# Expert stage: up-projection moved to plain fp32 matmuls on staged weights, with a six-slot weight ring

A Trainium2 kernel in raw Bass, reviewed for correctness before it was run.

## The reference

~~~python
import jax, jax.numpy as jnp
from jax import lax
import numpy as np
D_MODEL = 1024
BATCH = 1
SEQ = 1024
DEPTH = 1
DEC_BATCH = 1
DEC_SEQ = 64
PAST_LEN = 1024
CHUNK = 64
NORM_EPS = 1e-6
LOG_FLOOR = 1e-30
HG_HEADS = 4
HG_DK = 128
HG_DV = 128
HG_KW = HG_HEADS * HG_DK
HG_W = HG_HEADS * HG_DV
GLA_HEADS = 4
GLA_DK = 64
GLA_DV = 128
GLA_KW = GLA_HEADS * GLA_DK
GLA_W = GLA_HEADS * GLA_DV
GLA_GATE_RANK = 16
GLA_GATE_NORM = 16.0
IN_SPLITS = (HG_KW, HG_KW, HG_W, HG_W, GLA_KW, GLA_KW, GLA_W, GLA_W, GLA_GATE_RANK, D_MODEL, D_MODEL)
IN_COLS = sum(IN_SPLITS)
N_GROUPS = 4
EXPERTS_PER_GROUP = 8
N_EXPERTS = N_GROUPS * EXPERTS_PER_GROUP
TOPK_IN_GROUP = 2
D_EXPERT = 512
MOE_BLOCK = 128
kernel_name = 'hybrid_hgrn2_gla_hmoe_stream_step'
def rms_norm(x, g):
    xf = x.astype(jnp.float32)
    y = xf * lax.rsqrt(jnp.mean(xf * xf, axis=-1, keepdims=True) + NORM_EPS)
    return (y * g.astype(jnp.float32)).astype(x.dtype)
def gated_head_norm(o, g, gate):
    o = o.astype(jnp.float32)
    o = o * lax.rsqrt(jnp.mean(o * o, axis=-1, keepdims=True) + NORM_EPS) * g.astype(jnp.float32)
    return o * jax.nn.silu(gate.astype(jnp.float32))
def chunked_gated_linear_attention(q, k, v, log_a, s0):
    B, L, H, dk = q.shape
    dv = v.shape[-1]
    C = min(CHUNK, L)
    n = L // C
    def to_chunks(t):
        return t.astype(jnp.float32).reshape(B, n, C, H, t.shape[-1]).transpose(1, 0, 3, 2, 4)
    causal = jnp.tril(jnp.ones((C, C), dtype=bool))[:, :, None]
    causal_f = causal.astype(jnp.float32)
    def step(S, inp):
        qc, kc, vc, gc = inp
        b = jnp.cumsum(gc, axis=2)
        o_inter = jnp.einsum('bhtk,bhkv->bhtv', qc * jnp.exp(b), S)
        diff = b[:, :, :, None, :] - b[:, :, None, :, :]
        decay = jnp.exp(jnp.where(causal, diff, 0.0)) * causal_f
        scores = jnp.einsum('bhtk,bhsk,bhtsk->bhts', qc, kc, decay)
        o = o_inter + jnp.einsum('bhts,bhsv->bhtv', scores, vc)
        b_last = b[:, :, -1, :]
        S = jnp.exp(b_last)[..., None] * S + jnp.einsum(
            'bhsk,bhsv->bhkv', kc * jnp.exp(b_last[:, :, None, :] - b), vc)
        return S, o
    S, o = lax.scan(step, s0.astype(jnp.float32),
                    (to_chunks(q), to_chunks(k), to_chunks(v), to_chunks(log_a)))
    o = o.transpose(1, 0, 3, 2, 4).reshape(B, L, H, dv)
    return o, S
def token_mixer(h, s_hg, s_gla, lb, w_in, hg_onorm, w_gk2, b_gk, gla_onorm, w_br_a, w_br_b, w_out):
    B, L, _ = h.shape
    split_at = np.cumsum(IN_SPLITS)[:-1].tolist()
    hq, hf, hi, hog, gq, gk, gv, gog, glr, ga, gb = jnp.split(h @ w_in, split_at, axis=-1)
    def heads(t, n_h):
        return t.reshape(B, L, n_h, -1)
    z = heads(hf, HG_HEADS).astype(jnp.float32)
    lbh = lb.reshape(HG_HEADS, HG_DK)
    f = lbh + (1.0 - lbh) * jax.nn.sigmoid(z)
    log_f = jnp.log(jnp.maximum(f, LOG_FLOOR))
    k_hg = (1.0 - lbh) * jax.nn.sigmoid(-z)
    q_hg = jax.nn.silu(heads(hq, HG_HEADS).astype(jnp.float32)) * (HG_DK ** -0.5)
    o_hg, s_hg_new = chunked_gated_linear_attention(q_hg, k_hg, heads(hi, HG_HEADS), log_f, s_hg)
    o_hg = gated_head_norm(o_hg, hg_onorm, heads(hog, HG_HEADS)).reshape(B, L, HG_W).astype(h.dtype)
    log_g = jax.nn.log_sigmoid((glr @ w_gk2 + b_gk).astype(jnp.float32)) / GLA_GATE_NORM
    q_gla = heads(gq, GLA_HEADS).astype(jnp.float32) * (GLA_DK ** -0.5)
    o_gla, s_gla_new = chunked_gated_linear_attention(
        q_gla, heads(gk, GLA_HEADS), heads(gv, GLA_HEADS), heads(log_g, GLA_HEADS), s_gla)
    o_gla = gated_head_norm(o_gla, gla_onorm, heads(gog, GLA_HEADS)).reshape(B, L, GLA_W).astype(h.dtype)
    merged = jax.nn.sigmoid(ga) * (o_hg @ w_br_a) + jax.nn.sigmoid(gb) * (o_gla @ w_br_b)
    return merged @ w_out, s_hg_new.astype(s_hg.dtype), s_gla_new.astype(s_gla.dtype)
def routed_experts(xf, eid, wts, w_gate, w_up, w_down):
    T, D = xf.shape
    A = T * TOPK_IN_GROUP
    flat_e = eid.reshape(A).astype(jnp.int32)
    order = jnp.argsort(flat_e)
    sorted_e = flat_e[order]
    counts = jnp.zeros((N_EXPERTS,), jnp.int32).at[flat_e].add(1)
    starts = jnp.cumsum(counts) - counts
    padded = (counts + MOE_BLOCK - 1) // MOE_BLOCK * MOE_BLOCK
    pad_end = jnp.cumsum(padded)
    pad_start = pad_end - padded
    dest = pad_start[sorted_e] + jnp.arange(A, dtype=jnp.int32) - starts[sorted_e]
    n_blocks = -(-A // MOE_BLOCK) + N_EXPERTS
    buf = jnp.zeros((n_blocks * MOE_BLOCK, D), xf.dtype).at[dest].set(xf[order // TOPK_IN_GROUP])
    block_e = jnp.minimum(
        jnp.searchsorted(pad_end, jnp.arange(n_blocks, dtype=jnp.int32) * MOE_BLOCK, side='right'),
        N_EXPERTS - 1)
    def expert_block(args):
        xb, e = args
        return (jax.nn.silu(xb @ w_gate[e]) * (xb @ w_up[e])) @ w_down[e]
    yb = lax.map(expert_block, (buf.reshape(n_blocks, MOE_BLOCK, D), block_e)).reshape(-1, D)
    y_assign = jnp.zeros((A, D), yb.dtype).at[order].set(yb[dest])
    return jnp.einsum('tkd,tk->td', y_assign.reshape(T, TOPK_IN_GROUP, D), wts.astype(yb.dtype))
def hierarchical_moe(h, w_rg, b_rg, w_re, b_re, w_e_gate, w_e_up, w_e_down):
    B, L, D = h.shape
    xf = h.reshape(B * L, D)
    p_group = jax.nn.softmax((xf @ w_rg + b_rg).astype(jnp.float32), axis=-1)
    gp, gi = lax.top_k(p_group, 1)
    le = (xf @ w_re + b_re).astype(jnp.float32).reshape(-1, N_GROUPS, EXPERTS_PER_GROUP)
    le_sel = jnp.take_along_axis(le, gi[:, :, None], axis=1)[:, 0]
    ve, ie = lax.top_k(jax.nn.softmax(le_sel, axis=-1), TOPK_IN_GROUP)
    wts = gp * ve / jnp.sum(ve, axis=-1, keepdims=True)
    eid = gi * EXPERTS_PER_GROUP + ie
    y = routed_experts(xf, eid, wts, w_e_gate, w_e_up, w_e_down)
    return y.reshape(B, L, D).astype(h.dtype)
def run_trunk(x, c, s_hg_all, s_gla_all, lbs, w_ada, b_ada, norm_mix, norm_ffn, w_in, hg_onorm,
              w_gk2, b_gk, gla_onorm, w_br_a, w_br_b, w_out, w_rg, b_rg, w_re, b_re,
              w_e_gate, w_e_up, w_e_down, norm_final):
    new_hg, new_gla = [], []
    for l in range(DEPTH):
        mod = jax.nn.silu(c) @ w_ada[l] + b_ada[l]
        sh1, sc1, g1, sh2, sc2, g2 = jnp.split(mod[:, None, :], 6, axis=-1)
        h = rms_norm(x, norm_mix[l]) * (1.0 + sc1) + sh1
        m, s_hg, s_gla = token_mixer(h, s_hg_all[l], s_gla_all[l], lbs[l], w_in[l], hg_onorm[l],
                                     w_gk2[l], b_gk[l], gla_onorm[l], w_br_a[l], w_br_b[l], w_out[l])
        x = x + g1 * m
        h = rms_norm(x, norm_ffn[l]) * (1.0 + sc2) + sh2
        x = x + g2 * hierarchical_moe(h, w_rg[l], b_rg[l], w_re[l], b_re[l],
                                      w_e_gate[l], w_e_up[l], w_e_down[l])
        new_hg.append(s_hg)
        new_gla.append(s_gla)
    return rms_norm(x, norm_final), jnp.stack(new_hg), jnp.stack(new_gla)
def setup_inputs(seed: int = 0) -> dict:
    key = jax.random.key(seed)
    ks = jax.random.split(key, 32)
    f32 = jnp.float32
    def nrm(k, shape, scale):
        return jax.random.normal(k, shape, f32) * scale
    D = D_MODEL
    return {
        'x_prompt': nrm(ks[0], (BATCH, SEQ, D), 1.0),
        'x_sample': nrm(ks[1], (DEC_BATCH, DEC_SEQ, D), 1.0),
        'c_prompt': nrm(ks[2], (BATCH, D), 1.0),
        'c_sample': nrm(ks[3], (DEC_BATCH, D), 1.0),
        'state_hgrn': nrm(ks[4], (DEPTH, DEC_BATCH, HG_HEADS, HG_DK, HG_DV), 0.5),
        'state_gla': nrm(ks[5], (DEPTH, DEC_BATCH, GLA_HEADS, GLA_DK, GLA_DV), 2.0),
        'w_ada': nrm(ks[6], (DEPTH, D, 6 * D), 0.5 * D ** -0.5),
        'b_ada': nrm(ks[7], (DEPTH, 6 * D), 0.02),
        'norm_mix': 1.0 + nrm(ks[8], (DEPTH, D), 0.02),
        'norm_ffn': 1.0 + nrm(ks[9], (DEPTH, D), 0.02),
        'w_in': nrm(ks[10], (DEPTH, D, IN_COLS), D ** -0.5),
        'hg_lb': nrm(ks[11], (DEPTH, HG_KW), 0.5),
        'hg_onorm': 1.0 + nrm(ks[12], (DEPTH, HG_DV), 0.02),
        'w_gk2': nrm(ks[13], (DEPTH, GLA_GATE_RANK, GLA_KW), GLA_GATE_RANK ** -0.5),
        'b_gk': nrm(ks[14], (DEPTH, GLA_KW), 0.1),
        'gla_onorm': 1.0 + nrm(ks[15], (DEPTH, GLA_DV), 0.02),
        'w_br_a': nrm(ks[16], (DEPTH, HG_W, D), HG_W ** -0.5),
        'w_br_b': nrm(ks[17], (DEPTH, GLA_W, D), GLA_W ** -0.5),
        'w_out': nrm(ks[18], (DEPTH, D, D), D ** -0.5),
        'w_rg': nrm(ks[19], (DEPTH, D, N_GROUPS), D ** -0.5),
        'b_rg': nrm(ks[20], (DEPTH, N_GROUPS), 0.01),
        'w_re': nrm(ks[21], (DEPTH, D, N_EXPERTS), D ** -0.5),
        'b_re': nrm(ks[22], (DEPTH, N_EXPERTS), 0.01),
        'w_e_gate': nrm(ks[23], (DEPTH, N_EXPERTS, D, D_EXPERT), D ** -0.5),
        'w_e_up': nrm(ks[24], (DEPTH, N_EXPERTS, D, D_EXPERT), D ** -0.5),
        'w_e_down': nrm(ks[25], (DEPTH, N_EXPERTS, D_EXPERT, D), D_EXPERT ** -0.5),
        'norm_final': 1.0 + nrm(ks[26], (D,), 0.02),
    }
def reference(x_prompt, x_sample, c_prompt, c_sample, state_hgrn, state_gla, w_ada, b_ada, norm_mix,
              norm_ffn, w_in, hg_lb, hg_onorm, w_gk2, b_gk, gla_onorm, w_br_a, w_br_b, w_out, w_rg, b_rg,
              w_re, b_re, w_e_gate, w_e_up, w_e_down, norm_final):
    sm = jax.nn.softmax(hg_lb.astype(jnp.float32), axis=0)
    lbs = jnp.clip(jnp.cumsum(sm, axis=0) - sm[0], 0.0, 1.0)
    weights = (w_ada, b_ada, norm_mix, norm_ffn, w_in, hg_onorm, w_gk2, b_gk, gla_onorm, w_br_a, w_br_b,
               w_out, w_rg, b_rg, w_re, b_re, w_e_gate, w_e_up, w_e_down, norm_final)
    bp = x_prompt.shape[0]
    s_hg0 = jnp.zeros((DEPTH, bp, HG_HEADS, HG_DK, HG_DV), x_prompt.dtype)
    s_gla0 = jnp.zeros((DEPTH, bp, GLA_HEADS, GLA_DK, GLA_DV), x_prompt.dtype)
    y_prompt, hg_prompt, gla_prompt = run_trunk(x_prompt, c_prompt, s_hg0, s_gla0, lbs, *weights)
    y_sample, hg_sample, gla_sample = run_trunk(x_sample, c_sample, state_hgrn, state_gla, lbs, *weights)
    return (y_prompt, y_sample, hg_prompt, gla_prompt, hg_sample, gla_sample)
_drawn_inputs = setup_inputs
def setup_inputs(seed=0):
    import zlib
    import numpy as np
    out = dict(_drawn_inputs(seed))
    spreads = {}
    factors = {'state_hgrn': 8.0,
     'norm_ffn': 5.388,
     'hg_onorm': 8.0,
     'gla_onorm': 8.0,
     'b_rg': 8.0,
     'b_re': 8.0,
     'norm_final': 2.776}
    for name, (base, spread) in spreads.items():
        noise = np.random.default_rng([zlib.crc32(name.encode()), seed]).standard_normal(out[name].shape)
        drawn = base * np.exp(spread * noise) if base else spread * noise
        out[name] = __import__('jax').numpy.asarray(drawn.astype(out[name].dtype))
    for name, factor in factors.items():
        out[name] = (out[name] * factor).astype(out[name].dtype)
    return out
~~~

## The kernel before

This version passed the check below.

Parts that the change does not touch are left out, as marked.

~~~python
from contextlib import ExitStack
import numpy as np
import concourse.bass as bass
from concourse import mybir
F32 = mybir.dt.float32
F32R = mybir.dt.float32r
BF16 = mybir.dt.bfloat16
I32 = mybir.dt.int32
U32 = mybir.dt.uint32
ALU = mybir.AluOpType
ACT = mybir.ActivationFunctionType
AX = mybir.AxisListType
P = 128
D = 1024
KD = D // P
T_PROMPT = 1024
T_SAMPLE = 64
T = T_PROMPT + T_SAMPLE
NT = T_PROMPT // P
TILES = [(i * P, P) for i in range(NT)] + [(T_PROMPT, T_SAMPLE)]
COLS = [(0, 364), (364, 364), (728, 360)]
DV = 128
HG_HEADS, HG_DK = 4, 128
GLA_HEADS, GLA_DK, RANK = 4, 64, 16
IN_COLS = 5648
Q_HG, Z_HG, V_HG, G_HG, Q_GLA, K_GLA, V_GLA, G_GLA, LR, GATE_A, GATE_B = (
    0, 512, 1024, 1536, 2048, 2304, 2560, 3072, 3584, 3600, 4624)
EPS = 1e-6
LOG_FLOOR = float(np.log(np.float32(1e-30)))
HALVES = (64, 32, 16, 8, 4, 2, 1)
NL = len(HALVES)
START = 20
# ... lines 33 to 40 left out
class Stage:
# ... lines 42 to 48 left out
    def sb(self, name, shape, dtype=F32):
        return self.ctx.enter_context(self.nc.sbuf_tensor(f"{self.name}_{name}", shape, dtype))
    def psum(self, name, shape, dtype=F32):
        return self.ctx.enter_context(self.nc.psum_tensor(f"{self.name}_psum_{name}", shape, dtype))
    def sem(self, name):
        s = self.nc.alloc_semaphore(f"{self.name}_{name}")
        self.sems.append(s)
        return s
    def soft_sem(self, name):
        s = self.nc.alloc_semaphore(f"{self.name}_{name}")
# ... lines 59 to 74 left out
def condition(nc, a, mod_d, h_hi, h_lo, ident):
    AC = 512
    NA = 6 * D // AC
    FIRST = 2 * D // AC
# ... lines 79 to 285 left out
def mix_heads(nc, a, kind, h_hi, h_lo, ident, mix_d, gate_d, state_out, consts):
    HG = kind == "hg"
    SUB = 1 if HG else 2
    DK = P // SUB
    UNITS = (HG_HEADS if HG else GLA_HEADS // 2)
    NX = 2 if HG else 4
    SCALE = DK ** -0.5
# ... lines 293 to 300 left out
    NB = len(blocks)
    NC = len(COLS)
    def bank(e):
        return e % 2
    NS = (NT + 1) * SUB
# ... lines 306 to 308 left out
    with Stage(nc, kind) as s:
# ... lines 310 to 368 left out
        LG = 0 if HG else 1
        PB = NB + LG
        NG = SUB + NX
        NQ = 4 if HG else 0
        ND = 4 if HG else 3
        NDV = 3 if HG else 2
# ... lines 375 to 405 left out
        def _(pe):
# ... lines 407 to 416 left out
            with pe.Fori(0, UNITS) as it:
# ... lines 418 to 457 left out
                def outputs(j):
# ... lines 459 to 477 left out
                    nc.tensor.matmul(po, vt[:, :], sc[:, j % 2, 0:n], start=False, stop=True).then_inc(o_done, 1)
                    nc.tensor.matmul(p_u[ch, 0:DV], tok[0:n, i % 2, 0, ch], vt[0:n, :], start=True, stop=True).then_inc(u_done, 1)
                if not HG:
                    logits()
# ... lines 482 to 501 left out
        def keep_output(act, it, j):
# ... lines 503 to 505 left out
            act.wait_ge(o_out, landed(it * SUB))
            nc.scalar.activation(o[sub][:, t0:t0 + n], p_o[:, j % 2, 0:n], ACT.Copy).then_inc(o_kept, 1)
        @block.scalar
        def _(act):
            nc.scalar.preload_act_table_set("natural_log_exp_and_others")
            if not HG:
                for c, (c0, n) in enumerate(COLS):
                    act.wait_ge(lr_done, after(c + 1))
                    nc.scalar.activation(lr[:, c0:c0 + n], p_ms[0:RANK, 0:n], ACT.Copy).then_inc(lr_kept, 1)
            with act.Fori(0, UNITS) as it:
                def keep(pb, dst, func=ACT.Copy, **kw):
                    for c, (c0, n) in enumerate(COLS):
                        e = pb * NC + c
# ... lines 519 to 596 left out
                for j in range(NS):
                    i, sub = divmod(j, SUB)
                    t0, n = TILES[i]
                    if sub == 0:
                        act.wait_ge(tok_turned, after(it * (NT + 1) + i + 1))
                        act.wait_ge(u_done, after(it * NS + (i - 1) * SUB))
                        nc.scalar.activation(tok[0:n, i % 2, 0:1 + SUB, :], p_tok[0:n, 0:(1 + SUB) * P].rearrange("p (a c) -> p a c", c=P),
                                             ACT.Copy).then_inc(tok_kept, 1)
                    if j:
                        keep_output(act, it, j - 1)
# ... lines 607 to 636 left out
        def _(dve):
# ... lines 638 to 646 left out
            with dve.Fori(0, UNITS) as it:
                V = nc.vector
                if HG:
                    dve.wait_ge(decay_act, after(it * ND + 3))
                    V.scalar_tensor_tensor(out=t1[:, :], in0=k[:, :], scalar=0.0, in1=t1[:, :],
                                           op0=ALU.min, op1=ALU.subtract).then_inc(decay_dve, 1)
                    dve.wait_ge(decay_dve, after(it * NDV + 1))
                    dve.wait_ge(gate_out[0], landed(it * (NX // 2)))
                    V.tensor_scalar(t2[:, :], t1[:, :], LOG_FLOOR, None, ALU.max).then_inc(decay_dve, 1)
                    V.tensor_tensor(k[:, :], t1[:, :], k[:, :], ALU.subtract).then_inc(decay_dve, 1)
                    dve.wait_ge(decay_dve, after(it * NDV + 2))
                else:
                    dve.wait_ge(decay_act, after(it * ND + 3))
                    V.scalar_tensor_tensor(out=t1[:, :], in0=t2[:, :], scalar=0.0, in1=t1[:, :],
                                           op0=ALU.min, op1=ALU.subtract).then_inc(decay_dve, 1)
                    dve.wait_ge(decay_dve, after(it * NDV + 1))
                    V.tensor_scalar(t2[:, :], t1[:, :], 1.0 / 16.0, None, ALU.mult).then_inc(decay_dve, 1)
# ... lines 664 to 667 left out
                for l, h in enumerate(HALVES):
# ... lines 669 to 671 left out
                    r = bb[:, :, 0, h - 1:h].broadcast_to([P, end // (2 * h), h])
                    V.tensor_tensor(ll[:, :, 0, :], r, bb[:, :, 0, :], ALU.subtract).then_inc(lev_diff, 1)
                    V.tensor_tensor(ll[:, :, 1, :], bb[:, :, 1, :], r, ALU.subtract).then_inc(lev_diff, 1)
                for c0, n, m in ((0, P, NT), (T_PROMPT, T_SAMPLE, 1)):
                    bb = b[:, c0:c0 + n * m].rearrange("p (m n) -> p m n", n=n)
                    V.tensor_tensor(ke[:, c0:c0 + n * m].rearrange("p (m n) -> p m n", n=n),
                                    bb[:, :, n - 1:n].broadcast_to([P, m, n]), bb, ALU.subtract).then_inc(ke_diff, 1)
                if HG:
                    dve.wait_ge(q_act, after(it * NQ + 3))
                    V.scalar_tensor_tensor(out=qe[:, :], in0=q[:, :], scalar=0.0, in1=qe[:, :],
                                           op0=ALU.min, op1=ALU.subtract).then_inc(q_dve, 1)
                    dve.wait_ge(q_act, after(it * NQ + 4))
                    V.scalar_tensor_tensor(out=q[:, :], in0=q[:, :], scalar=SCALE, in1=qe[:, :],
# ... lines 685 to 701 left out
                def gate_half(n_):
# ... lines 703 to 705 left out
                    V.scalar_tensor_tensor(out=tmp[:, :], in0=src[:, :], scalar=0.0, in1=tmp[:, :],
                                           op0=ALU.min, op1=ALU.subtract).then_inc(gate_dve, 1)
                    if n_ < SUB:
                        dve.wait_ge(gate_act, after(per * it + 4 * n_ + 4))
# ... lines 710 to 729 left out
                for j in range(NS):
# ... lines 731 to 733 left out
                    if sub == SUB - 1:
                        src, dst = (i % 2, (i + 1) % 2) if i < NT else (2, 3)
                        dve.wait_ge(u_done, after(it * NS + j + 1))
                        if i >= 1:
                            dve.wait_ge(state_ready, after(it * (NT + 1) + i))
                        if i == NT:
                            dve.wait_ge(state_in, landed(it + 1))
                        V.scalar_tensor_tensor(out=state[:, dst, :], in0=state[:, src, :], scalar=eb_last[:, i:i + 1],
                                               in1=p_u[:, 0:DV], op0=ALU.mult, op1=ALU.add).then_inc(state_ready, 1)
                if not HG:
                    dve.wait_ge(proj_kept, after((it * PB + 1) * NC))
# ... lines 745 to 754 left out
def merge(nc, a, mix_d, gate_d, m_hi, m_lo):
    NC, K = len(COLS), 4
    with Stage(nc, "m") as s:
# ... lines 758 to 776 left out
        def _(sp):
            raise_to_start(sp, s)
            with sp.Fori(0, KD // 2) as i:
                for j in range(2):
# ... lines 781 to 783 left out
                    hold(sp, s)
                    sp.dma_start(w[:, j, 0:K], w_a[:, :, bass.ds(c0, P)]).then_inc(w_in[j], 16)
                    sp.dma_start(w[:, j, K:2 * K], w_b[:, :, bass.ds(c0, P)]).then_inc(w_in[j], 16)
                    sp.wait_ge(b_gated, after((2 * i + j - 1) * NC))
                    hold(sp, s)
# ... lines 789 to 792 left out
        def _(pool):
            with pool.Fori(0, KD // 2) as i:
                for j in range(2):
                    pool.wait_ge(w_in[j], landed(2 * i + 2))
                    pool.wait_ge(b_done, after((2 * i + j - 1) * NC))
                    hold(pool, s)
                    nc.gpsimd.tensor_copy(w_hi[:, j], w[:, j]).then_inc(w_hi_done, 1)
                    pool.wait_ge(w_hi_done, after(2 * i + j + 1))
                    hold(pool, s)
                    nc.gpsimd.tensor_tensor(w_lo[:, j], w[:, j], w_hi[:, j].bitcast(F32), ALU.subtract).then_inc(w_lo_done, 1)
        @block.scalar
        def _(act):
            for u in range(3):
                act.dma_start(mix[:, u, :], mix_d[u]).then_inc(mix_in[u], 16)
            for u in range(2 * K):
                act.wait_ge(mix_in[u % 3], landed(u // 3 + 1))
                nc.scalar.activation(mix_hi[:, u, :], mix[:, u % 3, :], ACT.Copy).then_inc(mix_hi_done, 1)
                if 1 <= u and u + 2 < 2 * K:
                    act.wait_ge(mix_lo_done, after(u))
                    act.dma_start(mix[:, (u + 2) % 3, :], mix_d[u + 2]).then_inc(mix_in[(u + 2) % 3], 16)
            with act.Fori(0, KD // 2) as i:
                for j in range(2):
                    act.wait_ge(piece_done, after((2 * i + j + 1) * NC))
                    nc.scalar.activation(m_hi[:, bass.ds(i * 2 + j, 1), :].rearrange("p a t -> p (a t)"), merged[:, j, :],
                                         ACT.Copy).then_inc(m_hi_done, 1)
        @block.vector
        def _(dve):
            V = nc.vector
            for u in range(2 * K):
                dve.wait_ge(mix_hi_done, after(u + 1))
                V.tensor_tensor(mix_lo[:, u, :], mix[:, u % 3, :], mix_hi[:, u, :].bitcast(F32), ALU.subtract).then_inc(mix_lo_done, 1)
            with dve.Fori(0, KD // 2) as i:
                for j in range(2):
# ... lines 826 to 836 left out
                    V.tensor_tensor(m_lo[:, bass.ds(i * 2 + j, 1), :].rearrange("p a t -> p (a t)"), merged[:, j, :],
                                    m_hi[:, bass.ds(i * 2 + j, 1), :].rearrange("p a t -> p (a t)").bitcast(F32),
                                    ALU.subtract).then_inc(m_lo_done, 1)
        @block.tensor
        def _(pe):
            with pe.Fori(0, KD // 2) as i:
                for j in range(2):
                    n0 = (2 * i + j) * NC
                    pe.wait_ge(w_lo_done, after(2 * i + j + 1))
                    for c, (c0, n) in enumerate(COLS):
                        pe.wait_ge(b_gated, after(n0 + max(c - 1, 0)))
                        for half, p_x, done in ((0, p_a, a_done), (K, p_b, b_done)):
                            for k in range(half, half + K):
                                if j == 0 and c == 0:
                                    pe.wait_ge(mix_lo_done, after(k + 1))
                                m = split_matmul(nc, p_x[:, c % 2, 0:n], (w_hi[:, j, k, :], w_lo[:, j, k, :]),
                                                 (mix_hi[:, k, c0:c0 + n], mix_lo[:, k, c0:c0 + n]), k == half, k == half + K - 1)
                            m.then_inc(done, 1)
def rstd_newton(V, eng, q, done, n0):
    V.tensor_scalar(q[:, 3:4], q[:, 0:1], EPS, q[:, 2:3], ALU.add, ALU.mult).then_inc(done, 1)
    eng.wait_ge(done, after(n0 + 1))
    V.tensor_scalar(q[:, 4:5], q[:, 3:4], q[:, 2:3], -0.5, ALU.mult, ALU.mult).then_inc(done, 1)
    eng.wait_ge(done, after(n0 + 2))
    V.tensor_scalar(q[:, 5:6], q[:, 4:5], 1.5, q[:, 2:3], ALU.add, ALU.mult).then_inc(done, 1)
    eng.wait_ge(done, after(n0 + 3))
def out_router(nc, a, mod_d, x2_d, h2_d, m_hi, m_lo, ident, consts, route):
    NTT = NT + 1
    eid, pos, wts, m_all = route["eid"], route["pos"], route["wts"], route["m_all"]
    with Stage(nc, "o") as s:
# ... lines 866 to 898 left out
        def _(sp):
            raise_to_start(sp, s)
            for k in range(KD):
                if k >= 4:
                    sp.wait_ge(w_lo_done, after(k - 3))
                sp.dma_start(w[:, k % 4, :], w_out[:, k, :]).then_inc(w_in[k % 4], 16)
            for g in range(2):
                for i, part in enumerate((2, 4, 3)):
                    sp.dma_start(rows[:, g, i, :], mod_d[g:g + 1, part * D:(part + 1) * D].partition_broadcast(P)).then_inc(rows_in, 16)
            sp.dma_start(x2[:, 0, :], a["norm_ffn"].partition_broadcast(P)).then_inc(rows_in, 16)
            sp.dma_start(w_r[:, :, 0:4], a["w_rg"].rearrange("l (k p) c -> p (l k) c", p=P)).then_inc(small_in, 16)
# ... lines 910 to 938 left out
        def _(act):
            nc.scalar.preload_act_table_set("natural_log_exp_and_others")
            for k in range(KD):
                act.wait_ge(w_in[k % 4], landed(k // 4 + 1))
                nc.scalar.activation(w_hi[:, k, :], w[:, k % 4, :], ACT.Copy).then_inc(w_hi_done, 1)
            def statistic(t):
                n = TILES[t][1]
# ... lines 946 to 957 left out
            def keep_turned(t):
                n = TILES[t][1]
                act.wait_ge(h2_turned, after(t + 1))
                if t:
                    act.wait_ge(logits_done, after(t))
                nc.scalar.activation(hT[:, :, 0:n], p_h[:, :, 0:n], ACT.Copy).then_inc(hT_ready, 1)
            def soft(t):
                n = TILES[t][1]
# ... lines 966 to 976 left out
        def _(dve):
            V = nc.vector
# ... lines 979 to 1002 left out
            def choose(t):
# ... lines 1004 to 1016 left out
                step(V.max(sub_top[0:n, :], sel[0:n, :]))
                V.tensor_tensor(diff, sub_top[0:n, 1:2], sub_top[0:n, 0:1], ALU.subtract).then_inc(diff_ready, 1)
                step(V.max_index(sub_i[0:n, :], sub_top[0:n, :], sel[0:n, :]))
                step(V.tensor_scalar(g8, group, 8.0, None, ALU.mult))
# ... lines 1021 to 1040 left out
            for k in range(KD):
                dve.wait_ge(w_hi_done, after(k + 1))
                V.tensor_tensor(w_lo[:, k, :], w[:, k % 4, :], w_hi[:, k, :].bitcast(F32), ALU.subtract).then_inc(w_lo_done, 1)
            dve.wait_ge(rows_in, landed(7))
            for g in range(2):
# ... lines 1046 to 1086 left out
                m.then_inc(logits_done, 1)
            def rank(t):
                n = TILES[t][1]
                pe.wait_ge(hot_ready, after(t + 1))
                if t:
                    pe.wait_ge(m_all_ready, after(t))
                else:
                    pe.wait_ge(ready, after(6))
                nc.tensor.matmul(p_r[0:n, 0:32], tri_b[0:n, 0:n], m_tile[0:n, :], start=True, stop=False)
                nc.tensor.matmul(p_r[0:n, 0:32], ones_b[:, 0:n], m_all[:, :], start=False, stop=True).then_inc(rank_done, 1)
            project(0)
            for t in range(NTT):
                if t + 1 < NTT:
                    project(t + 1)
                if t:
                    rank(t - 1)
                logits(t)
            rank(NT)
NE = 32
F = 512
CAP = 128
RING = 4
NOVER = 2 * T // (CAP + 1)
NSLOT = NE * CAP + NOVER * P
EMPTY = 8192
def weight_buffers(s):
    return {"stage": s, "w": s.sb("w", [P, RING, 4096]), "in": [s.sem(f"w_in{i}") for i in range(RING)]}
def weight_order():
    order = []
    for e in range(NE):
        order += [("g", e), ("u", e)] + ([("d", e - 1)] if e else [])
    return order + [("d", NE - 1)]
def weight_view(a, part, e):
    name = {"g": "w_e_gate", "u": "w_e_up", "d": "w_e_down"}[part]
    return a[name][0][e].rearrange("(k p) f -> p k f", p=P)
def weight_rows(ap, part):
    return ap.rearrange("p (k f) -> p k f", k=KD if part != "d" else F // P)
def dispatch(nc, a, consts, route, table_d, early):
    NTT = NT + 1
    NK = 2 * NTT
    eid, pos = (route[x][:, :, :].rearrange("p t k -> p (t k)") for x in ("eid", "pos"))
    with Stage(nc, "d") as s:
        ones_b = s.sb("ones_b", [P, P], BF16)
# ... lines 1130 to 1142 left out
        def _(sp):
            raise_to_start(sp, s)
            raise_to_start(sp, early["stage"])
            for i, (part, e) in enumerate(weight_order()[:RING]):
                sp.dma_start(weight_rows(early["w"][:, i, :], part), weight_view(a, part, e)).then_inc(early["in"][i], 16)
        @block.scalar
        def _(act):
# ... lines 1150 to 1170 left out
        def _(dve):
            V = nc.vector
# ... lines 1173 to 1196 left out
            step(V.tensor_scalar(over[:, :], pos, float(CAP), None, ALU.is_ge))
            step(V.tensor_tensor(slot[:, :], slot[:, :], over[:, :], ALU.mult))
            step(V.tensor_tensor(slot[:, :], slot[:, :], base[:, :], ALU.add))
            V.tensor_copy(dest[:, :], slot[:, :]).then_inc(slots_ready, 1)
            step(V.tensor_tensor(before[:, :, :], incl[0:1, :].unsqueeze(1).broadcast_to([1, NOVER, NE]),
                                 consts["count"][0:1, 0:NOVER].unsqueeze(2).broadcast_to([1, NOVER, NE]), ALU.is_le))
            step(V.tensor_reduce(owner[:, :], before[:, :, :], AX.X, ALU.add))
            step(V.tensor_scalar(owner[:, :], owner[:, :], float(NE - 1), None, ALU.min))
            step(V.tensor_copy(route["owner"][0:1, 0:NOVER], owner[:, :]))
            step(V.tensor_copy(route["n_extra"][0:1, 0:1], incl[0:1, NE - 1:NE]))
        @block.tensor
        def _(pe):
            pe.wait_ge(filled, after(3))
            nc.tensor.matmul(p_c[:, 0:NE], ones_b[:, :], route["m_all"][:, :], start=True, stop=True).then_inc(counted, 1)
def experts(nc, a, table_d, h2_d, y_d, ident, early):
    N, KF, HALF = CAP, F // P, 512
    order = weight_order()
    place = {m: i for i, m in enumerate(order)}
    with Stage(nc, "e") as s:
        w, w_in = early["w"], early["in"]
        g_hi, g_lo = s.sb("g_hi", [P, KD, F], F32R), s.sb("g_lo", [P, KD, F], F32R)
        u_hi, u_lo = s.sb("u_hi", [P, KD, F], F32R), s.sb("u_lo", [P, KD, F], F32R)
        d_hi, d_lo = s.sb("d_hi", [P, KF, D], F32R), s.sb("d_lo", [P, KF, D], F32R)
        tbl, src = s.sb("tbl", [N, NE], I32), s.sb("src", [N, NE], I32)
        xg, y = s.sb("xg", [N, 2, D]), s.sb("y", [N, 2, D])
        x_hi, x_lo = s.sb("x_hi", [P, KD, N], F32R), s.sb("x_lo", [P, KD, N], F32R)
        hid = s.sb("hid", [N, F])
        hid_hi, hid_lo = s.sb("hid_hi", [P, KF, N], F32R), s.sb("hid_lo", [P, KF, N], F32R)
        p_x, p_y = s.psum("x", [P, KD, N]), s.psum("y", [P, D])
        p_g, p_u, p_h = s.psum("g", [P, F]), s.psum("u", [P, F]), s.psum("h", [P, KF, N])
        tbl_in, src_ready, cleared = s.sem("tbl_in"), s.sem("src_ready"), s.sem("cleared")
        x_in, y_out = ([s.soft_sem(f"{x}{i}") for i in range(2)] for x in ("x_in", "y_out"))
        hi_done, lo_done = ({m: s.sem(f"{m}_{x}_done") for m in "gud"} for x in ("hi", "lo"))
        x_turned, x_hi_done, x_lo_done = s.sem("x_turned"), s.sem("x_hi_done"), s.sem("x_lo_done")
        g_done, u_done, d_done = s.sem("g_done"), s.sem("u_done"), s.sem("d_done")
        silu_act, silu_dve, hid_done = s.sem("silu_act"), s.sem("silu_dve"), s.sem("hid_done")
        h_turned, h_hi_done, h_lo_done, y_kept = s.sem("h_turned"), s.sem("h_hi_done"), s.sem("h_lo_done"), s.sem("y_kept")
        block = s.block()
        his, los, used = {"g": g_hi, "u": u_hi, "d": d_hi}, {"g": g_lo, "u": u_lo, "d": d_lo}, {"g": g_done, "u": u_done, "d": d_done}
        def staged(part, e):
            return weight_rows(w[:, place[part, e] % RING, :], part)
        @block.sync
        def _(sp):
            raise_to_start(sp, s)
            sp.dma_start(tbl[:, :], table_d[0:NE * N, :].rearrange("(e p) o -> p (e o)", p=N),
                         allow_slow_non_contiguous=True).then_inc(tbl_in, 16)
            sp.wait_ge(x_in[1], arrived(0))
            for i, (part, e) in enumerate(order):
                if i >= RING:
                    was, of = order[i - RING]
                    sp.wait_ge(lo_done[was], after(of + 1))
                    sp.dma_start(staged(part, e), weight_view(a, part, e)).then_inc(w_in[i % RING], 16)
        @block.gpsimd
        def _(pool):
            nc.gpsimd.memset(xg[:, :, :], 0.0).then_inc(cleared, 1)
            def gather(e):
                if e >= 2:
                    pool.wait_ge(x_turned, after(e - 1))
                nc.gpsimd.indirect_dma_start(out=xg[:, e % 2, :], out_offset=None, in_=h2_d,
                                             in_offset=bass.IndirectOffsetOnAxis(ap=src[:, e:e + 1], axis=0),
                                             bounds_check=T - 1, oob_is_err=False).then_inc(x_in[e % 2], 16)
            def scatter(e):
                pool.wait_ge(y_kept, after(e + 1))
                nc.gpsimd.indirect_dma_start(out=y_d, out_offset=bass.IndirectOffsetOnAxis(ap=tbl[:, e:e + 1], axis=0),
                                             in_=y[:, e % 2, :], in_offset=None,
                                             bounds_check=2 * T - 1, oob_is_err=False).then_inc(y_out[e % 2], 16)
            pool.wait_ge(cleared, after(1))
            pool.wait_ge(src_ready, after(1))
            gather(0)
            gather(1)
            for e in range(NE):
                if e + 2 < NE:
                    gather(e + 2)
                if e:
                    scatter(e - 1)
            scatter(NE - 1)
            for b in range(2):
                pool.wait_ge(y_out[b], arrived(NE // 2 - 1))
        @block.scalar
        def _(act):
            nc.scalar.preload_act_table_set("natural_log_exp_and_others")
            def high(part, e):
                act.wait_ge(w_in[place[part, e] % RING], landed(place[part, e] // RING + 1))
                if e:
                    act.wait_ge(used[part], after(e))
                nc.scalar.activation(his[part][:, :, :], staged(part, e), ACT.Copy).then_inc(hi_done[part], 1)
            def x_high(e):
                act.wait_ge(x_turned, after(e + 1))
                nc.scalar.activation(x_hi[:, :, :], p_x[:, :, :], ACT.Copy).then_inc(x_hi_done, 1)
            def silu(e):
                act.wait_ge(g_done, after(e + 1))
                nc.scalar.activation(hid[:, :], p_g[0:N, :], ACT.Abs).then_inc(silu_act, 1)
                act.wait_ge(silu_act, after(4 * e + 1))
                nc.scalar.activation(hid[:, :], hid[:, :], ACT.Exp, scale=-1.0).then_inc(silu_act, 1)
                act.wait_ge(silu_act, after(4 * e + 2))
                nc.scalar.activation(hid[:, :], hid[:, :], ACT.Ln, bias=1.0).then_inc(silu_act, 1)
                act.wait_ge(silu_dve, after(2 * e + 1))
                nc.scalar.activation(hid[:, :], hid[:, :], ACT.Exp).then_inc(silu_act, 1)
            def hidden_high(e):
                act.wait_ge(h_turned, after(e + 1))
                nc.scalar.activation(hid_hi[:, :, :], p_h[:, :, :], ACT.Copy).then_inc(h_hi_done, 1)
            def keep_y(e):
                act.wait_ge(d_done, after(e + 1))
                if e >= 2:
                    act.wait_ge(y_out[e % 2], arrived(e // 2 - 1))
                nc.scalar.activation(y[:, e % 2, :], p_y[0:N, :], ACT.Copy).then_inc(y_kept, 1)
            high("g", 0)
            x_high(0)
            high("u", 0)
            for e in range(NE):
                silu(e)
                if e + 1 < NE:
                    high("g", e + 1)
                    x_high(e + 1)
                    high("u", e + 1)
                if e:
                    keep_y(e - 1)
                hidden_high(e)
                high("d", e)
            keep_y(NE - 1)
        @block.vector
        def _(dve):
            V = nc.vector
            dve.wait_ge(tbl_in, landed(1))
            V.tensor_scalar(src[:, :], tbl[:, :], 1, None, ALU.logical_shift_right).then_inc(src_ready, 1)
            def low(part, e):
                dve.wait_ge(hi_done[part], after(e + 1))
                V.tensor_tensor(los[part][:, :, :], staged(part, e), his[part][:, :, :].bitcast(F32), ALU.subtract).then_inc(lo_done[part], 1)
            def x_low(e):
                dve.wait_ge(x_hi_done, after(e + 1))
                V.tensor_tensor(x_lo[:, :, :], p_x[:, :, :], x_hi[:, :, :].bitcast(F32), ALU.subtract).then_inc(x_lo_done, 1)
            def hidden(e):
                dve.wait_ge(silu_act, after(4 * e + 3))
                V.scalar_tensor_tensor(out=hid[:, :], in0=p_g[0:N, :], scalar=0.0, in1=hid[:, :],
                                       op0=ALU.min, op1=ALU.subtract).then_inc(silu_dve, 1)
                dve.wait_ge(silu_act, after(4 * e + 4))
                V.tensor_tensor(hid[:, :], hid[:, :], p_g[0:N, :], ALU.mult).then_inc(silu_dve, 1)
                dve.wait_ge(silu_dve, after(2 * e + 2))
                dve.wait_ge(u_done, after(e + 1))
                V.tensor_tensor(hid[:, :], hid[:, :], p_u[0:N, :], ALU.mult).then_inc(hid_done, 1)
            def hidden_low(e):
                dve.wait_ge(h_hi_done, after(e + 1))
                V.tensor_tensor(hid_lo[:, :, :], p_h[:, :, :], hid_hi[:, :, :].bitcast(F32), ALU.subtract).then_inc(h_lo_done, 1)
            low("g", 0)
            x_low(0)
            low("u", 0)
            for e in range(NE):
                hidden(e)
                if e + 1 < NE:
                    low("g", e + 1)
                    x_low(e + 1)
                    low("u", e + 1)
                hidden_low(e)
                low("d", e)
        @block.tensor
        def _(pe):
            def turn_x(e):
                pe.wait_ge(x_in[e % 2], arrived(e // 2))
                if e:
                    pe.wait_ge(x_lo_done, after(e))
                for k in range(KD):
                    m = nc.tensor.transpose(p_x[:, k, :], xg[:, e % 2, k * P:(k + 1) * P], ident[0:N, 0:N])
                m.then_inc(x_turned, 1)
            def gate_up(e):
                pe.wait_ge(x_lo_done, after(e + 1))
                for part, p, done in (("g", p_g, g_done), ("u", p_u, u_done)):
                    pe.wait_ge(lo_done[part], after(e + 1))
                    if e:
                        pe.wait_ge(hid_done, after(e))
                    for k in range(KD):
                        m = split_matmul(nc, p[0:N, :], (x_hi[:, k, :], x_lo[:, k, :]),
                                         (his[part][:, k, :], los[part][:, k, :]), k == 0, k == KD - 1)
                    m.then_inc(done, 1)
            def turn_hidden(e):
                pe.wait_ge(hid_done, after(e + 1))
                if e:
                    pe.wait_ge(h_lo_done, after(e))
                for f in range(KF):
                    m = nc.tensor.transpose(p_h[:, f, :], hid[:, f * P:(f + 1) * P], ident[0:N, 0:N])
                m.then_inc(h_turned, 1)
            def down(e):
                pe.wait_ge(h_lo_done, after(e + 1))
                pe.wait_ge(lo_done["d"], after(e + 1))
                if e:
                    pe.wait_ge(y_kept, after(e))
                for c in range(0, D, HALF):
                    for f in range(KF):
                        m = split_matmul(nc, p_y[0:N, c:c + HALF], (hid_hi[:, f, :], hid_lo[:, f, :]),
                                         (d_hi[:, f, c:c + HALF], d_lo[:, f, c:c + HALF]), f == 0, f == KF - 1)
                m.then_inc(d_done, 1)
            pe.wait_ge(cleared, after(1))
            turn_x(0)
            for e in range(NE):
                gate_up(e)
# ... lines 1391 to 1396 left out
def overflow(nc, a, route, table_d, h2_d, y_d, ident):
    N, FIRST, COUNT, KF = P, NE * CAP, NOVER, F // P
    with Stage(nc, "v") as s:
# ... lines 1400 to 1433 left out
        def _(pool):
# ... lines 1435 to 1440 left out
            with pool.If(n > 0):
                with pool.Fori(0, n) as e:
# ... lines 1443 to 1445 left out
                    pool.wait_ge(gi_ready, after(e + 1))
                    pool.wait_ge(x_turned, after(e))
                    hold(pool, s)
                    nc.gpsimd.indirect_dma_start(out=xg[:, :], out_offset=None, in_=h2_d,
# ... lines 1450 to 1462 left out
        def _(act):
            nc.scalar.preload_act_table_set("natural_log_exp_and_others")
            n = number(act)
            with act.If(n > 0):
                with act.Fori(0, n) as e:
                    act.wait_ge(x_turned, after(e + 1))
                    act.wait_ge(u_done, after(e))
                    nc.scalar.activation(xT[:, :, :].rearrange("p (a k) n -> p a (k n)", a=2), p_x[:, :, 0:4 * N], ACT.Copy).then_inc(xT_ready, 1)
                    act.wait_ge(g_done, after(e + 1))
                    act.wait_ge(y_done, after(e))
                    nc.scalar.activation(act_t[:, :], p_g[:, :], ACT.Abs).then_inc(silu_act, 1)
                    act.wait_ge(silu_act, after(e * 4 + 1))
                    nc.scalar.activation(act_t[:, :], act_t[:, :], ACT.Exp, scale=-1.0).then_inc(silu_act, 1)
# ... lines 1476 to 1480 left out
                    act.wait_ge(y_out, arrived(e))
                    nc.scalar.activation(y[:, :], p_y[0:N, :], ACT.Copy).then_inc(y_kept, 1)
        @block.vector
        def _(dve):
            V = nc.vector
# ... lines 1486 to 1488 left out
            with dve.If(n > 0):
                with dve.Fori(0, n) as e:
                    dve.wait_ge(silu_act, after(e * 4 + 3))
                    V.scalar_tensor_tensor(out=act_t[:, :], in0=p_g[:, :], scalar=0.0, in1=act_t[:, :],
                                           op0=ALU.min, op1=ALU.subtract).then_inc(silu_dve, 1)
                    dve.wait_ge(silu_act, after(e * 4 + 4))
                    V.tensor_tensor(act_t[:, :], act_t[:, :], p_g[:, :], ALU.mult).then_inc(silu_dve, 1)
                    dve.wait_ge(silu_dve, after(e * 2 + 2))
                    dve.wait_ge(u_done, after(e + 1))
                    V.tensor_tensor(act_t[:, :], act_t[:, :], p_u[:, :], ALU.mult).then_inc(hid_ready, 1)
        @block.tensor
        def _(pe):
            pe.wait_ge(cleared, after(1))
            n = number(pe)
            with pe.If(n > 0):
                with pe.Fori(0, n) as e:
# ... lines 1505 to 1507 left out
                    for k in range(KD):
                        m = nc.tensor.transpose(p_x[:, k // 4, (k % 4) * N:(k % 4 + 1) * N], xg[:, k * P:(k + 1) * P], ident[0:N, 0:N])
                    m.then_inc(x_turned, 1)
                    pe.wait_ge(xT_ready, after(e + 1))
                    for w, p, into, done in ((w_g, p_g, g_in, g_done), (w_u, p_u, u_in, u_done)):
                        pe.wait_ge(into, landed(e + 1))
                        pe.wait_ge(hid_ready, after(e))
                        for f in range(KF):
                            for k in range(KD):
                                m = nc.tensor.matmul(p[:, f * N:(f + 1) * N], w[:, k, f * P:(f + 1) * P], xT[:, k, :],
                                                     start=(k == 0), stop=(k == KD - 1))
                        m.then_inc(done, 1)
                    pe.wait_ge(hid_ready, after(e + 1))
                    pe.wait_ge(d_in, landed(e + 1))
# ... lines 1522 to 1528 left out
def combine(nc, a, mod_d, x2_d, y_d, outs, consts, route):
    NTT = NT + 1
    wts = route["wts"]
    with Stage(nc, "z") as s:
# ... lines 1533 to 1577 left out
        def _(act):
            nc.scalar.preload_act_table_set("natural_log_exp_and_others")
            def scale_y(t):
                n = TILES[t][1]
                act.wait_ge(y_in[t % 4], landed(t // 4 + 1))
                if t >= 3:
                    act.wait_ge(y_summed, after(t - 2))
                nc.scalar.activation(y1[0:n, t % 3, :], y[0:n, t % 4, 0, :], ACT.Copy, scale=wts[0:n, t, 0:1]).then_inc(y_scaled, 1)
            scale_y(0)
            scale_y(1)
# ... lines 1588 to 1600 left out
        def _(dve):
            V = nc.vector
# ... lines 1603 to 1623 left out
INPUTS = ["x_prompt", "x_sample", "c_prompt", "c_sample", "state_hgrn", "state_gla", "w_ada", "b_ada", "norm_mix",
# ... lines 1625 to 1634 left out
NMASK = NL * 64
def program(nc, a, outs, scratch):
    with Stage(nc, "all") as s:
# ... lines 1638 to 1645 left out
        NTT = NT + 1
# ... lines 1647 to 1682 left out
OUTPUTS = [(1, T_PROMPT, D), (1, T_SAMPLE, D), (1, 1, HG_HEADS, HG_DK, DV), (1, 1, GLA_HEADS, GLA_DK, DV),
           (1, 1, HG_HEADS, HG_DK, DV), (1, 1, GLA_HEADS, GLA_DK, DV)]
SCRATCH = {"mod": ((2, 6 * D), F32), "mix": ((8, P, T), F32), "gate": ((16, P, T), F32), "x2": ((T, D), F32), "h2": ((T, D), F32),
           "y": ((2 * T, D), F32), "table": ((NSLOT, 1), I32)}
def kernel(**inputs):
# ... lines 1688 to 1691 left out
    for name, x in [(n, inputs[n]) for n in INPUTS] + [("shapes", shape_constants())]:
        x = np.ascontiguousarray(x)
        arrays[f"in_{name}"] = x
        a[name] = nc.dram_tensor(f"in_{name}", x.shape, mybir.dt.from_np(x.dtype), kind="ExternalInput").ap()
    outs = [nc.dram_tensor(f"out_{i}", shape, F32, kind="ExternalOutput").ap() for i, shape in enumerate(OUTPUTS)]
    scratch = {n: nc.dram_tensor(f"scratch_{n}", shape, dtype).ap() for n, (shape, dtype) in SCRATCH.items()}
# ... lines 1698 to 1701 left out
~~~

## The change

The expert stage no longer splits the up weights into high and low float32r parts. TensorE multiplies a kept fp32 copy of the transposed tokens, `xT`, straight against the staged weights. This removes one ScalarE pass and one VectorE pass over 16 KiB per partition for each expert. The SBUF freed by `u_hi` and `u_lo` pays for two more ring slots, so weight loads run further ahead, and a staged up slot is released by `u_done` instead of a low-part semaphore.

~~~diff
--- before.py
+++ after.py
@@ -1104,9 +1104,9 @@
             rank(NT)
 NE = 32
 F = 512
 CAP = 128
-RING = 4
+RING = 6
 NOVER = 2 * T // (CAP + 1)
 NSLOT = NE * CAP + NOVER * P
 EMPTY = 8192
 def weight_buffers(s):
@@ -1214,26 +1214,27 @@
     place = {m: i for i, m in enumerate(order)}
     with Stage(nc, "e") as s:
         w, w_in = early["w"], early["in"]
         g_hi, g_lo = s.sb("g_hi", [P, KD, F], F32R), s.sb("g_lo", [P, KD, F], F32R)
-        u_hi, u_lo = s.sb("u_hi", [P, KD, F], F32R), s.sb("u_lo", [P, KD, F], F32R)
         d_hi, d_lo = s.sb("d_hi", [P, KF, D], F32R), s.sb("d_lo", [P, KF, D], F32R)
         tbl, src = s.sb("tbl", [N, NE], I32), s.sb("src", [N, NE], I32)
         xg, y = s.sb("xg", [N, 2, D]), s.sb("y", [N, 2, D])
+        xT = s.sb("xT", [P, KD, N])
         x_hi, x_lo = s.sb("x_hi", [P, KD, N], F32R), s.sb("x_lo", [P, KD, N], F32R)
         hid = s.sb("hid", [N, F])
         hid_hi, hid_lo = s.sb("hid_hi", [P, KF, N], F32R), s.sb("hid_lo", [P, KF, N], F32R)
         p_x, p_y = s.psum("x", [P, KD, N]), s.psum("y", [P, D])
         p_g, p_u, p_h = s.psum("g", [P, F]), s.psum("u", [P, F]), s.psum("h", [P, KF, N])
         tbl_in, src_ready, cleared = s.sem("tbl_in"), s.sem("src_ready"), s.sem("cleared")
         x_in, y_out = ([s.soft_sem(f"{x}{i}") for i in range(2)] for x in ("x_in", "y_out"))
-        hi_done, lo_done = ({m: s.sem(f"{m}_{x}_done") for m in "gud"} for x in ("hi", "lo"))
-        x_turned, x_hi_done, x_lo_done = s.sem("x_turned"), s.sem("x_hi_done"), s.sem("x_lo_done")
+        hi_done, lo_done = ({m: s.sem(f"{m}_{x}_done") for m in "gd"} for x in ("hi", "lo"))
+        x_turned, x_kept, x_hi_done, x_lo_done = s.sem("x_turned"), s.sem("x_kept"), s.sem("x_hi_done"), s.sem("x_lo_done")
         g_done, u_done, d_done = s.sem("g_done"), s.sem("u_done"), s.sem("d_done")
         silu_act, silu_dve, hid_done = s.sem("silu_act"), s.sem("silu_dve"), s.sem("hid_done")
         h_turned, h_hi_done, h_lo_done, y_kept = s.sem("h_turned"), s.sem("h_hi_done"), s.sem("h_lo_done"), s.sem("y_kept")
         block = s.block()
-        his, los, used = {"g": g_hi, "u": u_hi, "d": d_hi}, {"g": g_lo, "u": u_lo, "d": d_lo}, {"g": g_done, "u": u_done, "d": d_done}
+        his, los, used = {"g": g_hi, "d": d_hi}, {"g": g_lo, "d": d_lo}, {"g": g_done, "d": d_done}
+        read = {"g": lo_done["g"], "u": u_done, "d": lo_done["d"]}
         def staged(part, e):
             return weight_rows(w[:, place[part, e] % RING, :], part)
         @block.sync
         def _(sp):
@@ -1243,9 +1244,9 @@
             sp.wait_ge(x_in[1], arrived(0))
             for i, (part, e) in enumerate(order):
                 if i >= RING:
                     was, of = order[i - RING]
-                    sp.wait_ge(lo_done[was], after(of + 1))
+                    sp.wait_ge(read[was], after(of + 1))
                     sp.dma_start(staged(part, e), weight_view(a, part, e)).then_inc(w_in[i % RING], 16)
         @block.gpsimd
         def _(pool):
             nc.gpsimd.memset(xg[:, :, :], 0.0).then_inc(cleared, 1)
@@ -1281,9 +1282,11 @@
                     act.wait_ge(used[part], after(e))
                 nc.scalar.activation(his[part][:, :, :], staged(part, e), ACT.Copy).then_inc(hi_done[part], 1)
             def x_high(e):
                 act.wait_ge(x_turned, after(e + 1))
-                nc.scalar.activation(x_hi[:, :, :], p_x[:, :, :], ACT.Copy).then_inc(x_hi_done, 1)
+                nc.scalar.activation(xT[:, :, :], p_x[:, :, :], ACT.Copy).then_inc(x_kept, 1)
+                act.wait_ge(x_kept, after(e + 1))
+                nc.scalar.activation(x_hi[:, :, :], xT[:, :, :], ACT.Copy).then_inc(x_hi_done, 1)
             def silu(e):
                 act.wait_ge(g_done, after(e + 1))
                 nc.scalar.activation(hid[:, :], p_g[0:N, :], ACT.Abs).then_inc(silu_act, 1)
                 act.wait_ge(silu_act, after(4 * e + 1))
@@ -1301,15 +1304,13 @@
                     act.wait_ge(y_out[e % 2], arrived(e // 2 - 1))
                 nc.scalar.activation(y[:, e % 2, :], p_y[0:N, :], ACT.Copy).then_inc(y_kept, 1)
             high("g", 0)
             x_high(0)
-            high("u", 0)
             for e in range(NE):
                 silu(e)
                 if e + 1 < NE:
                     high("g", e + 1)
                     x_high(e + 1)
-                    high("u", e + 1)
                 if e:
                     keep_y(e - 1)
                 hidden_high(e)
                 high("d", e)
@@ -1323,9 +1324,9 @@
                 dve.wait_ge(hi_done[part], after(e + 1))
                 V.tensor_tensor(los[part][:, :, :], staged(part, e), his[part][:, :, :].bitcast(F32), ALU.subtract).then_inc(lo_done[part], 1)
             def x_low(e):
                 dve.wait_ge(x_hi_done, after(e + 1))
-                V.tensor_tensor(x_lo[:, :, :], p_x[:, :, :], x_hi[:, :, :].bitcast(F32), ALU.subtract).then_inc(x_lo_done, 1)
+                V.tensor_tensor(x_lo[:, :, :], xT[:, :, :], x_hi[:, :, :].bitcast(F32), ALU.subtract).then_inc(x_lo_done, 1)
             def hidden(e):
                 dve.wait_ge(silu_act, after(4 * e + 3))
                 V.scalar_tensor_tensor(out=hid[:, :], in0=p_g[0:N, :], scalar=0.0, in1=hid[:, :],
                                        op0=ALU.min, op1=ALU.subtract).then_inc(silu_dve, 1)
@@ -1338,36 +1339,39 @@
                 dve.wait_ge(h_hi_done, after(e + 1))
                 V.tensor_tensor(hid_lo[:, :, :], p_h[:, :, :], hid_hi[:, :, :].bitcast(F32), ALU.subtract).then_inc(h_lo_done, 1)
             low("g", 0)
             x_low(0)
-            low("u", 0)
             for e in range(NE):
                 hidden(e)
                 if e + 1 < NE:
                     low("g", e + 1)
                     x_low(e + 1)
-                    low("u", e + 1)
                 hidden_low(e)
                 low("d", e)
         @block.tensor
         def _(pe):
             def turn_x(e):
                 pe.wait_ge(x_in[e % 2], arrived(e // 2))
                 if e:
                     pe.wait_ge(x_lo_done, after(e))
+                    pe.wait_ge(x_kept, after(e))
                 for k in range(KD):
                     m = nc.tensor.transpose(p_x[:, k, :], xg[:, e % 2, k * P:(k + 1) * P], ident[0:N, 0:N])
                 m.then_inc(x_turned, 1)
             def gate_up(e):
                 pe.wait_ge(x_lo_done, after(e + 1))
-                for part, p, done in (("g", p_g, g_done), ("u", p_u, u_done)):
-                    pe.wait_ge(lo_done[part], after(e + 1))
-                    if e:
-                        pe.wait_ge(hid_done, after(e))
-                    for k in range(KD):
-                        m = split_matmul(nc, p[0:N, :], (x_hi[:, k, :], x_lo[:, k, :]),
-                                         (his[part][:, k, :], los[part][:, k, :]), k == 0, k == KD - 1)
-                    m.then_inc(done, 1)
+                pe.wait_ge(lo_done["g"], after(e + 1))
+                if e:
+                    pe.wait_ge(hid_done, after(e))
+                for k in range(KD):
+                    m = split_matmul(nc, p_g[0:N, :], (x_hi[:, k, :], x_lo[:, k, :]), (g_hi[:, k, :], g_lo[:, k, :]), k == 0, k == KD - 1)
+                m.then_inc(g_done, 1)
+                i = place["u", e]
+                pe.wait_ge(w_in[i % RING], landed(i // RING + 1))
+                pe.wait_ge(x_kept, after(e + 1))
+                for k in range(KD):
+                    m = nc.tensor.matmul(p_u[0:N, :], xT[:, k, :], staged("u", e)[:, k, :], start=(k == 0), stop=(k == KD - 1))
+                m.then_inc(u_done, 1)
             def turn_hidden(e):
                 pe.wait_ge(hid_done, after(e + 1))
                 if e:
                     pe.wait_ge(h_lo_done, after(e))
~~~

## The check

The check is the build for the chip, then a run in the instruction-level simulator with its race detector on. The run must end, and the outputs must be finite and agree with the reference within bounds. The ways it can end:

A. it passes
B. a data race: two accesses to the same memory (SBUF, PSUM or DRAM) that nothing orders, a PSUM bank conflict among them
C. a semaphore race: a wait that different increments can meet, or an increment or clear that is not ordered with a wait and can change what the wait sees
D. deadlock or hang: instructions wait on each other for ever, whether the build finds the cycle, the simulator stops, or the run times out
E. NaN or inf turns up in an output or on the way
F. wrong values: finite, but they differ from the reference by more than the check allows
G. a read of memory that was never written or still holds another tile's data, or an access out of bounds
H. the build refuses the kernel: no space, an operand or instruction that the hardware rules do not allow, or a check of the builder such as low-precision accumulation
I. the chip stops the program with an error

## The review, before the run

**Ring slots.** The order is g0, u0, then g_e at 3e-1, u_e at 3e and d_(e-1) at 3e+1, with d31 at 95, so there are 96 loads. With `RING = 6`, g_e replaces g_(e-2), u_e replaces u_(e-2) and d_e replaces d_(e-2). The exceptions are u2 over g0, d1 over u0 and d31 over g30. `sp.wait_ge(read[was], after(of + 1))` names the last reader in every case. For g and d that is the low subtraction, which itself waits for the high copy. For u it is the last up matmul.

**Counts on `w_in`.** Load i adds 16 to `w_in[i % RING]`, and its consumer waits for `landed(i // RING + 1)`. The next load on that semaphore is issued only after the previous occupant was consumed. Two loads therefore never share a semaphore in flight, and no wait can be met by a later load. Dispatch raises the whole early stage and issues `weight_order()[:RING]`, so all six semaphores get their base and first load. TensorE now waits for the up load itself: `pe.wait_ge(w_in[i % RING], landed(i // RING + 1))`.

**Deadlock.** SP issues g_e, u_e, d_(e-1) in order.
- g_(e+1), wanted by ScalarE in trip e, sits behind u_(e-2) done, the low part of d_(e-3) and the low part of g_(e-1). All belong to earlier trips.
- d_e, wanted late in trip e, sits behind `u_done` for e-1 and the low part of d_(e-2). TensorE finishes up e-1 before the gate of e, and `silu(e)` needs that gate.
- d31 needs only the low part of g30. No cycle was found.

**`xT`.** ScalarE writes it. ScalarE (`x_hi` copy), VectorE (`x_low`) and TensorE (up matmuls) read it.
- The ScalarE read follows `act.wait_ge(x_kept, after(e + 1))`.
- VectorE follows `x_hi_done`, and TensorE waits for `x_kept`.
- The overwrite for e+1 waits only for `x_turned`. `turn_x(e + 1)` waits for `x_lo_done` at `after(e + 1)`, which covers both the VectorE and ScalarE reads.
- The up matmuls of e are covered only if `turn_x(e + 1)` follows `gate_up(e)` on TensorE. That call is in left-out lines. The earlier version needed the same order for `x_hi`, which its up matmuls read, and it passed. The Trainium skill's TensorE page says matmuls complete in program order.

**`x_hi`, `x_lo`, `g_hi`, `g_lo`.** The same chains as before hold, with one reader group fewer. `high("g", e + 1)` still waits for `g_done`.

**PSUM.** `p_x` is now read only by the first ScalarE copy, and `turn_x` waits for `x_kept` before rewriting it. For `p_u`, the `hid_done` wait before the gate matmuls also covers the later up matmuls on the same engine. Bank use stays at 2+2+1+1+1 = 7. The up output is 512 fp32, exactly one bank, with `start` on k = 0 and `stop` on k = 7.

**Shapes and dtypes.** `xT[:, k, :]` is [128, 128], and `staged("u", e)[:, k, :]` is [128, 512]. Both are fp32, so no float32r operand is mixed in. The overflow path feeds TensorE unsplit weights in the same way. `hi_done` and `lo_done` lose "u", and nothing still indexes it.

**Space.** Before, in KiB per partition: 64 ring, 96 split weights, 8 `xg`, 8 `y`, 8 `x_hi`/`x_lo`, 6 hidden, about 190 in all. After: 96, 64, 8, 8, 4 `xT`, 8, 6, about 194 plus 0.25 for the tables. The Trainium skill's SBUF page gives about 208 KiB usable on trn2, which leaves near 14 KiB for identity, constants and routing tables. The visible ones are small. The 68 KiB `m_hi`/`m_lo` pair cannot be alive here, since the earlier version would not have fitted.

**Numerics.** Plain fp32 products replace a three-part split, so accuracy should not fall. Routing is upstream and untouched. `xg` is cleared, so unused rows stay finite.

**Least trusted place.** The `xT` overwrite deserves the least trust, because it relies on TensorE order in unseen lines. Next is the SBUF total, because the outer allocations are not shown.

A 87%, B 4%, C 1%, D 2%, E 0.5%, F 1.5%, G 0.5%, H 3%, I 0.5%

Forecast: A

## The result

The version passed the check. It also gave the right result on a Trainium2 chip.

## An earlier try

An earlier version of this change failed with a data race:

~~~text
PsumBankConflict: PSUM bank conflict (core 0): DVE READ(e_psum_x) and the earlier Activation READ(e_psum_x) both use PSUM bank 0, partitions 0-31, and nothing orders them: the earlier instruction is Activation instruction #750 and engine DVE is only synchronized with Activation instructions through #749. Two engines may not access one 2048-byte PSUM bank within the same 32-partition quadrant at the same time, reads included and whether or not their bytes overlap (here partitions 0-127 on Activation and 0-127 on DVE): the bank is one single-ported RAM per partition and the hardware does not arbitrate. On trn2 the NEFF runs to completion and NRT reports TRAINIUM_NC_ERROR_TYPE_PSUM_COLLISION (NRT_EXEC_COMPLETED_WITH_ERR, code 1004), a colliding read can return corrupted data and a colliding Activation or DVE write is mostly dropped; measured for every pairing of a PE write, an Activation read or write and a DVE read or write in one block, clean across quadrants and across banks. Order the two with a semaphore wait, or put them on different banks. (neuron-cc's scheduler fences such pairs, in a pass concourse does not run; Tile serializes the accesses to each PSUM bank.)
[cut]
~~~

From that version to this one:

~~~diff
--- before.py
+++ after.py
@@ -1277,20 +1277,21 @@
         def _(act):
             nc.scalar.preload_act_table_set("natural_log_exp_and_others")
             def high(part, e):
                 act.wait_ge(w_in[place[part, e] % RING], landed(place[part, e] // RING + 1))
                 if e:
                     act.wait_ge(used[part], after(e))
                 nc.scalar.activation(his[part][:, :, :], staged(part, e), ACT.Copy).then_inc(hi_done[part], 1)
             def x_high(e):
                 act.wait_ge(x_turned, after(e + 1))
-                nc.scalar.activation(x_hi[:, :, :], p_x[:, :, :], ACT.Copy).then_inc(x_hi_done, 1)
                 nc.scalar.activation(xT[:, :, :], p_x[:, :, :], ACT.Copy).then_inc(x_kept, 1)
+                act.wait_ge(x_kept, after(e + 1))
+                nc.scalar.activation(x_hi[:, :, :], xT[:, :, :], ACT.Copy).then_inc(x_hi_done, 1)
             def silu(e):
                 act.wait_ge(g_done, after(e + 1))
                 nc.scalar.activation(hid[:, :], p_g[0:N, :], ACT.Abs).then_inc(silu_act, 1)
                 act.wait_ge(silu_act, after(4 * e + 1))
                 nc.scalar.activation(hid[:, :], hid[:, :], ACT.Exp, scale=-1.0).then_inc(silu_act, 1)
                 act.wait_ge(silu_act, after(4 * e + 2))
                 nc.scalar.activation(hid[:, :], hid[:, :], ACT.Ln, bias=1.0).then_inc(silu_act, 1)
                 act.wait_ge(silu_dve, after(2 * e + 1))
                 nc.scalar.activation(hid[:, :], hid[:, :], ACT.Exp).then_inc(silu_act, 1)
@@ -1318,19 +1319,19 @@
         def _(dve):
             V = nc.vector
             dve.wait_ge(tbl_in, landed(1))
             V.tensor_scalar(src[:, :], tbl[:, :], 1, None, ALU.logical_shift_right).then_inc(src_ready, 1)
             def low(part, e):
                 dve.wait_ge(hi_done[part], after(e + 1))
                 V.tensor_tensor(los[part][:, :, :], staged(part, e), his[part][:, :, :].bitcast(F32), ALU.subtract).then_inc(lo_done[part], 1)
             def x_low(e):
                 dve.wait_ge(x_hi_done, after(e + 1))
-                V.tensor_tensor(x_lo[:, :, :], p_x[:, :, :], x_hi[:, :, :].bitcast(F32), ALU.subtract).then_inc(x_lo_done, 1)
+                V.tensor_tensor(x_lo[:, :, :], xT[:, :, :], x_hi[:, :, :].bitcast(F32), ALU.subtract).then_inc(x_lo_done, 1)
             def hidden(e):
                 dve.wait_ge(silu_act, after(4 * e + 3))
                 V.scalar_tensor_tensor(out=hid[:, :], in0=p_g[0:N, :], scalar=0.0, in1=hid[:, :],
                                        op0=ALU.min, op1=ALU.subtract).then_inc(silu_dve, 1)
                 dve.wait_ge(silu_act, after(4 * e + 4))
                 V.tensor_tensor(hid[:, :], hid[:, :], p_g[0:N, :], ALU.mult).then_inc(silu_dve, 1)
                 dve.wait_ge(silu_dve, after(2 * e + 2))
                 dve.wait_ge(u_done, after(e + 1))
                 V.tensor_tensor(hid[:, :], hid[:, :], p_u[0:N, :], ALU.mult).then_inc(hid_done, 1)
~~~

## Why

**The two readers of `p_x`.** This is the place the earlier try decides. There, ScalarE copied `p_x` to `x_hi` with `.then_inc(x_hi_done, 1)`, then copied `p_x` again to `xT`. `x_low` waited only for `x_hi_done` and read `p_x` on VectorE. The first copy's increment says nothing about the second copy, so two engines could read one bank at once.

The tool reported this as a `DVE READ(e_psum_x)` against an `Activation READ(e_psum_x)`, with VectorE synchronized through #749 and the conflict on #750. That fits the two copies in their earlier order. Neither access was a write. The Trainium skill's page "PSUM — Partial Sum Buffer" states that a bank and 32-partition quadrant cannot serve two engines at once, reads included.

The passing version leaves one reader of `p_x`. Its only evacuation is `nc.scalar.activation(xT[:, :, :], p_x[:, :, :], ACT.Copy).then_inc(x_kept, 1)`. The `x_hi` copy and `x_low` both take `xT` from SBUF. For TensorE's next write, `turn_x` waits for `x_lo_done` and `x_kept`. In the final order the first implies the second, because `x_low` follows the `x_hi` copy, and that copy follows `act.wait_ge(x_kept, after(e + 1))`. In the earlier try `x_lo_done` did not cover the second copy.

**Reading `xT` after writing it.** The ScalarE copy to `x_hi` reads what the same engine has just written, and the `x_kept` wait orders the two. Without that wait the read could come before the write has landed (not run).

**Overwriting `xT`.** `x_high(e + 1)` waits for `x_turned`. The transposes behind that increment wait for `x_lo_done`, which covers the VectorE read and, through `x_hi_done`, the ScalarE read.

The up matmuls are covered by TensorE's program order. Before the loop only `turn_x(0)` is called, and `gate_up(e)` opens each trip, so `turn_x(1)` must follow `gate_up(0)`. For later trips the exact line is left out, but the race detector accepted the whole run. A transpose moved ahead of the up matmuls would let ScalarE rewrite `xT` under them (not run).

**Ring slots.** An up slot now has TensorE as its last reader. `read = {"g": lo_done["g"], "u": u_done, "d": lo_done["d"]}` and `sp.wait_ge(read[was], after(of + 1))` hold the slot until the up matmuls end. For instance, load 7 is d1 and replaces load 1, u0, so it waits for the first `u_done`. Releasing that slot on `g_done` would let the DMA overwrite weights being multiplied (not run). On arrival, TensorE waits on the slot's own `w_in` at `landed(i // RING + 1)`.

**`p_u`.** The single `hid_done` wait before the gate matmuls also covers the up matmuls, because both are on TensorE. `hid_done` is raised by the VectorE instruction that reads `p_u` last.

**Space and numerics.** Dropping `u_hi` and `u_lo` frees 32 KiB per partition. Two ring slots take 32 KiB and `xT` takes 4, and the build accepted it. The plain product reads `xT` and the staged weights, both fp32, in one group from k = 0 to k = 7.

**Not settled.** The remaining error against the reference is not shown. Nothing shown gives the speed, and no run shown leaves out the now implied `x_kept` waits on TensorE.

## On a chip

The version gave the right result on a Trainium2 chip, so correctness on that run is known; the number of runs and the speed are not shown. The skill's PSUM page, measured on trn2, adds that near the edge of an overlap a colliding read can return wrong data without the error being raised.

## The review in hindsight

The forecast of A was right. The step that decided it is "`p_x` is now read only by the first ScalarE copy, and `turn_x` waits for `x_kept` before rewriting it." Its first half is the property the earlier try lacked, and the review found it by listing the readers of the bank. The `xT` list went equally far: three readers, each with its own wait, and a separate argument for the overwrite.

The ring table also holds when counted out, including the odd cases u2 over g0, d1 over u0 and d31 over g30.

One small weakness is that the review made the `xT` overwrite its least trusted place because `turn_x(e + 1)` sits in left-out lines. The printed calls settle the first trip: only `turn_x(0)` stands before the loop, and `gate_up(e)` is the first call inside it. `gate_up(1)` cannot start without the second transpose, so that transpose must come between `gate_up(0)` and `gate_up(1)`. The review's own argument, that the earlier version already needed the same order for `x_hi`, covers the later trips.

## What to carry to other kernels

When a change adds a second copy out of a PSUM tile, list every access by engine, bank and 32-partition quadrant: two unordered reads of one bank and quadrant from different engines can collide, as a read and a write can. A semaphore on the first copy does not order the second, so check which instruction carries the increment that the other engine waits for. Evacuating once to SBUF and letting all further readers use that copy removed the conflict here. When a staged buffer gets a new last reader, check that its release waits for that reader's completion and for every other reader which that wait does not imply.
